# A change to a kernel

A Trainium2 kernel in raw Bass. Each change is traced through the code before it is run; then its result is given, and at the end why.

## The inputs

From the reference program:

~~~python
D_MODEL = 1024
BATCH = 1
SEQ = 512
DEPTH = 2
GRID_W = 64
CTX_LEN = 256
EPS = 1e-6
F32 = jnp.float32
N_EVEN = (DEPTH + 1) // 2
N_ODD = DEPTH // 2
SSD_HEADS = 16
SSD_HEAD_DIM = 64
SSD_INNER = SSD_HEADS * SSD_HEAD_DIM
SSD_GROUPS = 2
SSD_R = SSD_HEADS // SSD_GROUPS
SSD_STATE = 128
SSD_BC = SSD_GROUPS * SSD_STATE
SSD_CHUNK = 128
DT_MIN = 1e-3
DT_MAX = 1e-1
MLSTM_HEADS = 4
MLSTM_QK_DIM = 128
MLSTM_V_DIM = 256
MLSTM_QK = MLSTM_HEADS * MLSTM_QK_DIM
MLSTM_INNER = MLSTM_HEADS * MLSTM_V_DIM
MLSTM_CHUNK = 128
CONV_K = 3
CONV_CH = SSD_INNER + 2 * SSD_BC + 2 * MLSTM_QK
CONV_SPLITS = (SSD_INNER, SSD_BC, SSD_BC, MLSTM_QK, MLSTM_QK)
EVEN_SPLITS = (CONV_CH, SSD_INNER, MLSTM_INNER, MLSTM_INNER, 2 * SSD_HEADS, 2 * MLSTM_HEADS, 2 * MLSTM_HEADS)
EVEN_PROJ = sum(EVEN_SPLITS)
EVEN_MIX = SSD_INNER + MLSTM_INNER
ATT_HEAD_DIM = 64
SWA_HEADS = 8
SWA_KV_HEADS = 2
DENSE_HEADS = 8
DENSE_KV_HEADS = 2
WINDOW = 128
BLOCK = 128
ROPE_THETA = 10000.0
N_GROUPS = 4
~~~

The reference program's inputs, by name, type and shape:

~~~text
x: float32 [1, 512, 1024]
c: float32 [1, 1024]
ctx: float32 [1, 256, 1024]
c_ctx: float32 [1024]
ada_w: float32 [2, 1024, 6144]
ada_b: float32 [2, 6144]
norm1_w: float32 [2, 1024]
norm2_w: float32 [2, 1024]
ev_w_in: float32 [1, 1024, 5680]
ev_conv_w: float32 [1, 3, 2560]
ev_conv_b: float32 [1, 2560]
ev_dt_bias: float32 [1, 2, 16]
ev_a_log: float32 [1, 2, 16]
ev_d_skip: float32 [1, 16]
ev_ssd_norm_w: float32 [1, 1024]
ev_ig_bias: float32 [1, 2, 4]
ev_fg_bias: float32 [1, 2, 4]
ev_mlstm_norm_w: float32 [1, 1024]
ev_w_out: float32 [1, 2048, 1024]
od_w_in: float32 [1, 1024, 1536]
od_sink: float32 [1, 8]
od_q_norm_w: float32 [1, 64]
od_k_norm_w: float32 [1, 64]
od_w_out: float32 [1, 1024, 1024]
moe_w_group: float32 [2, 1024, 4]
moe_w_expert: float32 [2, 1024, 16]
moe_w_gate: float32 [2, 4, 4, 1024, 256]
moe_w_up: float32 [2, 4, 4, 1024, 256]
moe_w_down: float32 [2, 4, 4, 256, 1024]
final_norm_w: float32 [1024]
~~~

## The kernel

This version passes the check below. Parts that the changes do not touch are left out, as marked.

~~~python
from contextlib import ExitStack
import numpy as np
import concourse.bass as bass
from concourse import mybir
from concourse.alu_op_type import AluOpType as ALU
F32 = mybir.dt.float32
BF16 = mybir.dt.bfloat16
I32 = mybir.dt.int32
ACT = mybir.ActivationFunctionType
AX = mybir.AxisListType
P = 128
D = 1024
KD = D // P
# ... lines 14 to 31 left out
def wait_alone(eng, sem, value, passed):
    eng.wait_ge(sem, value)
    eng.sem_inc(passed, 1)
# ... lines 35 to 73 left out
def phase_front(kit):
    nc, A, consts, aT = kit.nc, kit.A, kit.consts, kit.aT
    with ExitStack() as st:
        sb = lambda n, s, d=F32: st.enter_context(nc.sbuf_tensor(f"fr_{n}", s, d))
        ps = lambda n, s: st.enter_context(nc.psum_tensor(f"fr_{n}", s, F32))
# ... lines 79 to 86 left out
        S = lambda n: kit.sem("fr_" + n)
# ... lines 88 to 92 left out
        ss_ready, rs_half, rs_ready, xn_ready, x_turned, act_out, dve_out = (
            S(n) for n in ("ss_ready", "rs_half", "rs_ready", "xn_ready", "x_turned", "act_out", "dve_out"))
# ... lines 95 to 115 left out
        def _(act):
# ... lines 117 to 139 left out
            for T in range(NT):
                act.wait_ge(x_turned, T + 1)
# ... lines 142 to 149 left out
        def _(dve):
# ... lines 151 to 161 left out
            for T in range(NT):
                dve.wait_ge(x_turned, T + 1)
# ... lines 164 to 175 left out
        def _(pe):
# ... lines 177 to 181 left out
            for T in range(NT):
# ... lines 183 to 188 left out
                last.then_inc(x_turned, 1)
# ... lines 190 to 202 left out
        last = nc.tensor.matmul(out[32 * j:32 * j + 32, :], ccol[:, k, :], w[:, j * BANK:(j + 1) * BANK],
                                start=(k == 0), stop=(k == KD - 1))
# ... lines 205 to 233 left out
    kit.w_tail = scope.enter_context(kit.nc.sbuf_tensor("ie_w_tail", [P, KD, TAILW], F32))
    kit.w_conv = [scope.enter_context(kit.nc.sbuf_tensor(f"ie_w_conv{h}", [P, KD, 2 * P], F32)) for h in range(2)]
    kit.tail_clear, kit.tail_loaded = kit.sem("ie_tail_clear"), kit.sem("ie_tail_loaded")
    kit.w_loaded = [kit.sem(f"ie_w_loaded{h}") for h in range(2)]
# ... lines 238 to 245 left out
    kit.clear_first, kit.load_first = clear_first, load_first
def phase_in_even(kit):
# ... lines 248 to 262 left out
    with ExitStack() as st:
# ... lines 264 to 293 left out
        S = lambda n: kit.sem("ie_" + n)
# ... lines 295 to 307 left out
        kit.z_stored = z_stored = [S(f"z_stored{s}") for s in range(4)]
# ... lines 309 to 325 left out
        def gates(dve, V, ch):
# ... lines 327 to 333 left out
            def chunks(x):
                return x[:, :].rearrange("r (t q) -> r t q", q=P)
# ... lines 336 to 346 left out
            dve.sem_inc(act_needs, 1)
# ... lines 348 to 391 left out
            ch(TT(chunks(r["f"]), sc["tot"][:, :].unsqueeze(2).to_broadcast([NDT, NT, P]), chunks(r["ac"]), ALU.subtract))
            ch(TT(chunks(g["bf"]), gc["min"][:, :].unsqueeze(2).to_broadcast([NML, NT, P]), chunks(g["M"]), ALU.subtract))
            ch(TT(chunks(g["bb"]), chunks(g["g"]), gc["end"][:, :].unsqueeze(2).to_broadcast([NML, NT, P]), ALU.subtract))
            ch(TT(gc["end2"][:, :], gc["min"][:, :], gc["end"][:, :], ALU.subtract))
            dve.sem_inc(act_needs, 1)
# ... lines 397 to 544 left out
        def _(pool):
# ... lines 546 to 568 left out
            for s in range(4):
                pool.sem_inc(stage_free[s], 1)
            kit.retire("fr_")
            for m in range(GROUPS):
# ... lines 573 to 575 left out
                if 2 <= m < GROUPS - 2:
                    pool.wait_ge(z_stored[(m - 2) % 4], (m - 2) // 4 * 16 + 16)
                    pool.sem_inc(stage_free[(m - 2) % 4], 1)
        @block.scalar
        def _(act):
# ... lines 581 to 615 left out
            for s in range(4):
                act.sem_inc(z_taken[s], 1)
            zvo_out(act)
        @block.vector
        def _(dve):
            V = nc.vector
            ch = Chain(dve, chain_v)
            for _n in range(2):
                dve.sem_inc(u_free, 1)
                dve.sem_inc(tok_ready, 1)
# ... lines 626 to 629 left out
            def taps(p):
                h = p % 2
                for t in range(2):
# ... lines 633 to 643 left out
                    dve.sem_inc(u_free, 1)
# ... lines 645 to 690 left out
    after = kit.room5[:, 2 * (NT + 1) * D:RING * SLOT]
    kit.room, kit.beside = after[:, 0:20 * TOK], after[:, 20 * TOK:20 * TOK + 2 * BANK]
# ... lines 693 to 699 left out
    kit.rc_tiles = {n: [part(*shape) for _d in range(2)] for n, shape in (
        ("bcq", (12, P)), ("xb", (SSD_HEADS * SSD_P + SSD_GROUPS * SSD_STATE,)), ("kt", (ML_HEADS, ML_QK)), ("v1", (ML_HEADS, ML_V + 1)),
        ("mt", (SSD_HEADS, P)), ("pt", (ML_HEADS, P)), ("qw", (ML_HEADS, P)))}
    kit.rc_loaded = {n: [kit.sem(f"rc_{n}_loaded{d}") for d in range(2)] for n in kit.rc_tiles}
# ... lines 704 to 713 left out
def phase_recurrent(kit):
# ... lines 715 to 725 left out
    with ExitStack() as st:
        sb = lambda n, s: st.enter_context(nc.sbuf_tensor(f"rc_{n}", s, F32))
        two = lambda n, s: [sb(f"{n}{d}", s) for d in range(2)]
        ps = lambda n, s: st.enter_context(nc.psum_tensor(f"rc_{n}", s, F32))
# ... lines 730 to 740 left out
        S = lambda n: kit.sem("rc_" + n)
# ... lines 742 to 750 left out
        y_last, kit.wr_loaded = S("y_last"), S("wr_loaded")
        first_skip, first_gated, first_squared, first_mean, first_root = (
            S(n) for n in ("first_skip", "first_gated", "first_squared", "first_mean", "first_root"))
        kit.first_loaded = first_loaded = S("first_loaded")
# ... lines 755 to 933 left out
        def _(pe):
            MM = nc.tensor.matmul
            def scores(n):
# ... lines 937 to 941 left out
                for g in range(SSD_GROUPS):
                    MM(ps_s[:, BANK + g * P:BANK + (g + 1) * P], bcq[d][:, g, :], bcq[d][:, 2 + g, :], start=True, stop=True)
                for h in range(ML_HEADS):
                    last = MM(ps_s[:, h * P:(h + 1) * P], bcq[d][:, 8 + h, :], bcq[d][:, 4 + h, :], start=True, stop=True)
                last.then_inc(scores_ready, 1)
            def step(n):
                d = n % 2
                if n >= 2:
# ... lines 950 to 953 left out
                    for g in range(SSD_GROUPS):
                        last = MM(ps_a[:, g * BANK:(g + 1) * BANK], bcq[d][:, 2 + g, :], hst[d][:, g * QUARTER:(g + 1) * QUARTER, :], start=True, stop=True)
# ... lines 956 to 961 left out
                    for h in range(ML_HEADS):
                        MM(ps_n[:, h, 0:NV1], qw[d][:, h, :], cst[d][:, h, :], start=True, stop=False)
# ... lines 964 to 969 left out
                for h in range(ML_HEADS):
                    last = MM(ps_n[:, h, 0:NV1], pt[d][:, h, :], v1[d][:, h, :], start=(n < 2), stop=True)
# ... lines 972 to 977 left out
                for h in range(SSD_HEADS):
                    if h % QUARTER == 0:
                        pe.wait_ge(mt_ready, n * SSD_GROUPS + h // QUARTER + 1)
                    last = MM(ps_a[:, h * SSD_P:(h + 1) * SSD_P], mt[d][:, h, :], xdt[d][:, h, :], start=True, stop=True)
# ... lines 982 to 988 left out
                for g in range(SSD_GROUPS):
                    last = MM(ps_a[:, g * BANK:(g + 1) * BANK], xb[d][:, HD + g * P:HD + (g + 1) * P], xde[d][:, g * QUARTER:(g + 1) * QUARTER, :], start=True, stop=True)
# ... lines 991 to 993 left out
                for h in range(ML_HEADS):
                    last = MM(ps_n[:, h, 0:NV1], kw[d][:, h, :], v1[d][:, h, :], start=True, stop=True)
# ... lines 996 to 1099 left out
def phase_out(kit, layer, sources, w_out, K, h_out):
# ... lines 1101 to 1110 left out
    with ExitStack() as st:
        sb = lambda n, s, d=F32: st.enter_context(nc.sbuf_tensor(f"po{layer}_{n}", s, d))
        ps = lambda n, s: st.enter_context(nc.psum_tensor(f"po{layer}_{n}", s, F32))
        w = kit.room5[:, 2 * (NT + 1) * D:RING * SLOT].rearrange("p (k d) -> p k d", d=D) if even else None
        gate, sc2, sh2 = ([sb(f"{n}{s}", [P, D]) for s in range(len(sources))] for n in ("gate", "sc2", "sh2"))
# ... lines 1116 to 1137 left out
        S = lambda n: kit.sem(f"po{layer}_" + n)
# ... lines 1139 to 1146 left out
        kit.t_stored = t_stored
# ... lines 1148 to 1197 left out
        def _(pool):
# ... lines 1199 to 1201 left out
            for s, (src, tile0, n_src, cond) in enumerate(sources):
                for dst, c, sem in ((gate[s], 2, gate_loaded[s]), (sc2[s], 4, mod_loaded[s]), (sh2[s], 3, mod_loaded[s])):
# ... lines 1204 to 1240 left out
        def _(act):
            ACTV = nc.scalar.activation
            def prepare(n):
# ... lines 1244 to 1255 left out
                act.sem_inc(ss_ready, 1)
# ... lines 1257 to 1297 left out
        def _(dve):
# ... lines 1299 to 1307 left out
            def scale(n, sums):
# ... lines 1309 to 1320 left out
                dve.sem_inc(in_free, 1)
# ... lines 1322 to 1324 left out
            def gates(n, c):
# ... lines 1326 to 1332 left out
                TT(n1[:, cols], ps_y[:, cols], gate[s][:, cols], ALU.mult).then_inc(gated, 1)
# ... lines 1334 to 1351 left out
            def fold_router():
                dve.wait_ge(cols_turned, 1)
                ch(V.tensor_copy(vcol[:, :, :].rearrange("p v k -> p (v k)"), ps_r[:, 32:32 + NV * KD]))
                dve.sem_inc(cols_out, 1)
# ... lines 1356 to 1362 left out
                dve.sem_inc(part_ready, 1)
            def take_shift():
                dve.wait_ge(part_summed, 1)
                ch(V.tensor_copy(shift[:, :, :].rearrange("p s n -> p (s n)"), ps_r[:, BANK - 20 * len(sources):BANK]))
                dve.sem_inc(cols_out, 1)
# ... lines 1368 to 1372 left out
            if even:
                dve.sem_inc(mix_ready, 1)
                dve.sem_inc(in_free, 1)
# ... lines 1376 to 1504 left out
NGRP, EPG, FF = 4, 4, 256
NEXP = NGRP * EPG
# ... lines 1507 to 1510 left out
class Places:
    def __init__(self, tiles, fixed, strips, order, ring):
# ... lines 1513 to 1517 left out
        self.last = {q: (len(self.items) - 1 - self.items[::-1].index(q)) // LANES for q in order}
# ... lines 1519 to 1521 left out
        self.before = {q: order[i - RING] if i >= RING else None for i, q in enumerate(order)}
        self.whole = ring[len(order) % RING]
        self.times = [len([q for q in order if self.slot[q] == s]) for s in range(RING)]
        self.ends = [max(self.last[q] for q in order if self.slot[q] == s) for s in range(RING)]
# ... lines 1526 to 1534 left out
PLACES = [Places(NT, 2, [5, 5, 2, 5, 5, 4, 4, 4, 3, 3, 3, 2, 2, 2, 2, 1], [0, 4, 1, 5, 13, 12, 10, 3, 7, 6, 9, 15, 11, 14, 8, 2], [0, 4, 1, 2, 3]),
# ... lines 1536 to 1544 left out
def host_route():
# ... lines 1546 to 1552 left out
    for layer, places in enumerate(PLACES):
        at = NROUTE + 3 * NEXP * layer
        r[:, at:at + NEXP] = [(places.fixed - e) * (1 << 18) if e < places.fixed else NEXP - 1 - e for e in range(NEXP)]
        r[:, at + NEXP:at + 2 * NEXP] = places.base
        r[:, at + 2 * NEXP:at + 3 * NEXP] = [LANE * n for n in places.strips]
    return r
def route_stage(kit, layer, tile0, N, st, ps_one, ps_two):
    nc, consts = kit.nc, kit.consts
    NQ, NE = 2 * N, NCK + 1
    places = PLACES[layer]
# ... lines 1563 to 1583 left out
    S = lambda n: kit.sem(f"rt{layer}_" + n)
    exp_asked, exp_given, chosen, counted, spread, placed, given, listed = (
        S(n) for n in ("exp_asked", "exp_given", "chosen", "counted", "spread", "placed", "given", "listed"))
    slots_ready, named, chain_v = S("slots_ready"), S("named"), S("chain_v")
    ids0_ready, hot0_ready, first_listed, first_ready, planned, weighed = (
        S(n) for n in ("ids0_ready", "hot0_ready", "first_listed", "first_ready", "planned", "weighed"))
    kit.planned, kit.weighed = planned, weighed
    def sync(sp):
        for tiles_stored in kit.t_stored:
            sp.wait_ge(tiles_stored, 16 * (N // 2))
        for piece in range(EARLY[layer], 3 * places.fixed):
# ... lines 1595 to 1598 left out
        for i, q in enumerate(places.order[:RING]):
# ... lines 1600 to 1602 left out
            if q >= places.fixed:
                e = sp.value_load(kit.plan[0:1, q:q + 1], min_val=0, max_val=NEXP - 1)
                kit.load_gu(sp, e, places.slot[q])
                kit.load_d(sp, e, places.slot[q])
# ... lines 1607 to 1646 left out
    def vector(dve):
# ... lines 1648 to 1660 left out
        dve.sem_inc(exp_asked, 1)
# ... lines 1662 to 1673 left out
        dve.sem_inc(exp_asked, 1)
# ... lines 1675 to 1686 left out
        STT(kit.slots_in[:, 0:1], first[:, 1:2], float(P), first[:, 0:1], ALU.mult, ALU.add).then_inc(first_ready, 1)
# ... lines 1688 to 1691 left out
        ch(V.tensor_copy(kit.plan[:, 0:NEXP], ident[:, :]))
        dve.sem_inc(named, 1)
# ... lines 1694 to 1703 left out
        ch(TS(shift[:, :], shift[:, :], float(P), float(P * places.passes), ALU.mult, ALU.add))
# ... lines 1705 to 1712 left out
            ch(TT(full[a][:, :, :], full[a][:, :, :], slots[:, :, :], ALU.mult))
            ch(RED(posf[:, :, a], full[a][:, :, :], AX.X, ALU.add))
        pos = posf[:, :, :].rearrange("p n a -> p (n a)")
        ch(TT(past[:, :, :], pos.unsqueeze(2).to_broadcast([P, NQ, NE]), tab[:, R_EDGE:R_EDGE + NE].unsqueeze(1).to_broadcast([P, NQ, NE]), ALU.is_ge))
        dve.sem_inc(spread, 1)
        ch(RED(reach[:, :], past[:, :, :], AX.X, ALU.add))
        ch(STT(row[:, :], reach[:, :], -float(P), pos, ALU.mult, ALU.add))
        TT(row_hot[:, :, :], tab[:, R_ROW:R_ROW + P].unsqueeze(1).to_broadcast([P, NQ, P]), row[:, :].unsqueeze(2).to_broadcast([P, NQ, P]), ALU.is_equal).then_inc(placed, 1)
        ch(TT(cmp[:, :, :], tab[:, R_NUM:R_NUM + MAXGEN].unsqueeze(2).to_broadcast([P, MAXGEN, NEXP]),
              end[:, :].unsqueeze(1).to_broadcast([P, MAXGEN, NEXP]), ALU.is_ge))
        ch(RED(cexp[:, :], cmp[:, :, :], AX.X, ALU.add))
        ch(TS(cexp[:, :], cexp[:, :], float(NEXP - 1), None, ALU.min))
        ch(V.tensor_copy(kit.plan[:, NEXP:NEXP + MAXGEN], cexp[:, :]))
        dve.wait_ge(listed, 1)
        ch(V.tensor_copy(sums[:, :, :], ps_list[:, 0:2 * NE].rearrange("p (a c) -> p a c", a=2)))
        ch(TT(split[:, :, :], sums[:, :, 0:NCK], sums[:, :, 1:NE], ALU.subtract))
        ch(STT(split[:, 0, :], split[:, 1, :], float(P), split[:, 0, :], ALU.mult, ALU.add))
        V.tensor_copy(kit.slots_in[:, 1:NCK], split[:, 0, 1:NCK]).then_inc(slots_ready, 1)
        ch(V.tensor_copy(kit.plan[:, NEXP + MAXGEN:NEXP + MAXGEN + 1], end[:, NEXP - 1:NEXP]))
        ch(V.tensor_copy(kit.pos[:, 0:N, :], posf[:, :, :]))
        dve.sem_inc(planned, 1)
    def weigh(dve):
        V = nc.vector
        TT, TS, RED = V.tensor_tensor, V.tensor_scalar, V.tensor_reduce
        ch = kit.route_chain
        dve.wait_ge(exp_given, 2)
        ch(RED(pg[:, :, 0], ex[:, :, :], AX.X, ALU.add))
        ch(TS(m1[:, :, :], e2[:, :, :], 1.0, None, ALU.add))
        ch(TT(pg[:, :, :], pg[:, :, :], m1[:, :, :], ALU.mult))
        ch(V.reciprocal(kit.wts[:, 0:N, 0:1], pg[:, :, :]))
        TT(kit.wts[:, 0:N, 1:2], kit.wts[:, 0:N, 0:1], e2[:, :, :], ALU.mult).then_inc(weighed, 1)
    return {"sync": sync, "gpsimd": gpsimd, "scalar": scalar, "tensor": tensor, "vector": vector, "weigh": weigh}
SLOT = 3 * KD * FF
def begin_weights(kit, layer):
    A = kit.A
    GU = 2 * KD * FF
    kit.wgu = [kit.slot[s][:, 0:GU].rearrange("p (c k f) -> p c k f", c=2, k=KD) for s in range(RING)]
    kit.wd = [kit.slot[s][:, GU:GU + FF // P * D].rearrange("p (k d) -> p k d", d=D) for s in range(RING)]
    kit.wgu_loaded, kit.wd_loaded = ([kit.sem(f"ex{layer}_{n}{j}") for j in range(RING)] for n in ("wgu_loaded", "wd_loaded"))
    kit.w_views = [A[n][layer].rearrange("g e (p k) f -> (g e) p k f", p=P) for n in ("moe_w_gate", "moe_w_up", "moe_w_down")]
    def load_c(sp, e, s, c):
        sp.dma_start(kit.wgu[s][:, c, :, :], kit.w_views[c][bass.ds(e, 1)].rearrange("a p k f -> p (a k) f")).then_inc(kit.wgu_loaded[s], 16)
    def load_gu(sp, e, s):
        for c in range(2):
            load_c(sp, e, s, c)
    def load_d(sp, e, s):
        sp.dma_start(kit.wd[s][:, :, :], kit.w_views[2][bass.ds(e, 1)].rearrange("a p k f -> p (a k) f")).then_inc(kit.wd_loaded[s], 16)
    kit.load_c, kit.load_gu, kit.load_d = load_c, load_gu, load_d
def load_early(kit, sp, layer, piece):
    q, c = piece // 3, piece % 3
    if c < 2:
        kit.load_c(sp, q, PLACES[layer].slot[q], c)
    else:
        kit.load_d(sp, q, PLACES[layer].slot[q])
def begin_experts(kit, layer, scope):
    nc = kit.nc
    kit.xg = [scope.enter_context(nc.sbuf_tensor(f"ex{layer}_xg{j}", [P, D], F32)) for j in range(2)]
    kit.x_loaded = [kit.sem(f"ex{layer}_x_loaded{j}") for j in range(2)]
    def gather_pass(pool, c):
        pool.indirect_dma_start(out=kit.xg[c % 2][:, :], out_offset=None, in_=kit.t,
                                in_offset=bass.IndirectOffsetOnAxis(ap=kit.slots_in[:, c:c + 1], axis=0)).then_inc(kit.x_loaded[c % 2], 16)
    kit.gather_pass = gather_pass
def phase_experts(kit, layer, tile0, N):
    nc, A, consts = kit.nc, kit.A, kit.consts
    places = PLACES[layer]
    NP = places.passes
    WHOLE = places.whole
    WB = NP % 2
    times, slot, nth = places.times, places.slot, places.nth
    held = [len([c for c in range(NP) if c % 2 == s]) for s in range(2)]
    with ExitStack() as st:
        sb = lambda n, s, d=F32: st.enter_context(nc.sbuf_tensor(f"ex{layer}_{n}", s, d))
        ps = lambda n, s: st.enter_context(nc.psum_tensor(f"ex{layer}_{n}", s, F32))
        two = lambda n, s, d=F32: [sb(f"{n}{j}", s, d) for j in range(2)]
        wgu, wd, xg = kit.wgu, kit.wd, kit.xg
        xT, hid, hT, y = two("xT", [P, KD, P]), two("hid", [P, FF]), two("hT", [P, FF // P, P]), two("y", [P, D])
        idx, root = sb("idx", [P, 1], I32), sb("root", [P, 1])
        ps_gu = [ps(f"ps_gu{j}", [P, 2, FF]) for j in range(2)]
        ps_h, ps_x, ps_d = ps("ps_h", [P, 2, FF]), ps("ps_x", [P, KD, P]), ps("ps_d", [P, D])
        S = lambda n: kit.sem(f"ex{layer}_" + n)
# ... lines 1793 to 1799 stand in the diff
        def chunks(eng):
            eng.wait_ge(kit.planned, 1)
            return eng.value_load(kit.plan[0:1, NEXP + MAXGEN:NEXP + MAXGEN + 1], min_val=1, max_val=MAXGEN)
        @block.sync
        def _(sp):
            route["sync"](sp)
            for i, (q, part) in enumerate(places.loads):
                e = sp.value_load(kit.plan[0:1, q:q + 1], min_val=0, max_val=NEXP - 1)
                if part == 0:
                    sp.wait_ge(gu_ready, places.last[places.before[q]] + 1)
                    kit.load_gu(sp, e, slot[q])
                else:
                    sp.wait_ge(d_ready, places.last[places.before[q]] + 1)
                    kit.load_d(sp, e, slot[q])
                if i == 9:
                    if layer == 0:
# ... lines 1816 to 1825 stand in the diff
            if layer == 0:
                for s in kit.odd_slots:
                    sp.wait_ge(d_ready, places.ends[s] + 1)
                kit.load_odd(sp)
            else:
                kit.final["sync"](sp)
# ... lines 1832 to 1847 stand in the diff
                for t in range(NT - CT):
                    kit.gather_final(pool, t)
        @block.tensor
        def _(pe):
            MM, TR = nc.tensor.matmul, nc.tensor.transpose
            def turn_x(c, s, loaded):
                pe.wait_ge(x_loaded[s], loaded)
                for k in range(KD):
                    last = TR(ps_x[:, k, :], xg[s][:, k * P:(k + 1) * P], consts[:, 0:P])
                last.then_inc(x_turned, 1)
            def turn_pass(c):
                if c:
                    pe.wait_ge(xT_act, c)
                    if c > 1:
                        pe.wait_ge(xT_dve, c - 1)
                turn_x(c, c % 2, c // 2 * 16 + 16)
            def gate_up(c):
                s = c % 2
                pe.wait_ge(xT_act, c + 1)
                if c:
                    pe.wait_ge(xT_dve, c)
                mine = places.items[c * LANES:(c + 1) * LANES]
                for q in sorted(set(mine)):
                    if places.first[q] == c:
                        pe.wait_ge(wgu_loaded[slot[q]], 32 * nth[q])
                for k in range(KD):
                    for j, q in enumerate(mine):
                        rows = slice(j * LANE, (j + 1) * LANE)
                        last = MM(ps_gu[s][rows, :, :], xT[s][:, k, rows], wgu[slot[q]][:, :, k, :], start=(k == 0), stop=(k == KD - 1))
                last.then_inc(gu_ready, 1)
            def turn_h(c, s):
                pe.wait_ge(hid_ready, c + 1)
                for k in range(FF // P):
                    last = TR(ps_h[:, s, k * P:(k + 1) * P], hid[s][:, k * P:(k + 1) * P], consts[:, 0:P])
                last.then_inc(h_turned, 1)
            def down(c):
                s = c % 2
                mine = places.items[c * LANES:(c + 1) * LANES]
                for q in sorted(set(mine)):
                    if places.first[q] == c:
                        pe.wait_ge(wd_loaded[slot[q]], 16 * nth[q])
                pe.wait_ge(hT_ready, c + 1)
                if c:
                    if layer == 0:
                        pe.wait_ge(y_act, c)
                    pe.wait_ge(y_dve, c)
                for h in range(2):
                    for k in range(FF // P):
                        for j, q in enumerate(mine):
                            rows = slice(j * LANE, (j + 1) * LANE)
# ... lines 1898 to 1903 stand in the diff
            turn_pass(1)
# ... lines 1905 to 1924 stand in the diff
                if layer == 0:
                    pe.wait_ge(y_act, i + NP)
                pe.wait_ge(y_dve, i + NP)
                for h in range(2):
                    for k in range(FF // P):
                        last = MM(ps_d[:, h * BANK:(h + 1) * BANK], hT[WB][:, k, :], wd[WHOLE][:, k, h * BANK:(h + 1) * BANK],
                                  start=(k == 0), stop=(k == FF // P - 1))
# ... lines 1932 to 1937 stand in the diff
                act.wait_ge(x_turned, c + 1)
                half = KD if whole else KD // 2
                nc.scalar.copy(xT[s][:, 0:half, :], ps_x[:, 0:half, :]).then_inc(xT_act, 1)
            def gate(c, s):
                act.wait_ge(gu_ready, c + 1)
                nc.scalar.activation(hid[s][:, :].rearrange("p (k q) -> p k q", q=P), ps_gu[s][:, 0, :].rearrange("p (q k) -> p k q", q=P), ACT.Silu).then_inc(silu_ready, 1)
            def give(c, s, stored):
                act.wait_ge(d_ready, c + 1)
                if layer == 0:
                    if stored is not None:
                        act.wait_ge(y_stored[s], stored)
                    nc.scalar.copy(y[s][:, 0:BANK], ps_d[:, 0:BANK]).then_inc(y_act, 1)
                    act.wait_ge(y_act, c + 1)
                act.wait_ge(y_dve, c + 1)
                act.dma_start(kit.y[bass.ds(c * P, P), :], y[s][:, :]).then_inc(y_stored[s], 16)
            route["scalar"](act)
            take_x(0, 0, whole=True)
# ... lines 1955 to 1973 stand in the diff
            if layer:
                kit.final["scalar"](act)
        @block.vector
        def _(dve):
            V = nc.vector
            def take_x(c, s):
                dve.wait_ge(x_turned, c + 1)
                V.tensor_copy(xT[s][:, KD // 2:KD, :], ps_x[:, KD // 2:KD, :]).then_inc(xT_dve, 1)
            def gate(c, s):
                turned = hid[s][:, :].rearrange("p (k q) -> p k q", q=P)
                dve.wait_ge(silu_ready, c + 1)
                V.tensor_tensor(turned, turned, ps_gu[s][:, 1, :].rearrange("p (q k) -> p k q", q=P), ALU.mult).then_inc(hid_ready, 1)
            def take_h(c, s):
                dve.wait_ge(h_turned, c + 1)
                V.tensor_copy(hT[s][:, :, :], ps_h[:, s, :].rearrange("p (k q) -> p k q", q=P)).then_inc(hT_ready, 1)
            def give(c, s, stored):
                dve.wait_ge(d_ready, c + 1)
                if stored is not None:
                    dve.wait_ge(y_stored[s], stored)
                if layer == 0:
                    V.tensor_copy(y[s][:, BANK:D], ps_d[:, BANK:D]).then_inc(y_dve, 1)
                else:
                    V.tensor_tensor(y[s][:, :], ps_d[:, :], kit.fgate[:, :], ALU.mult).then_inc(y_dve, 1)
            route["vector"](dve)
            gate(0, 0)
            take_x(1, 1)
            route["weigh"](dve)
# ... lines 2001 to 2017 stand in the diff
    nc, A = kit.nc, kit.A
    sb = lambda n, s: scope.enter_context(nc.sbuf_tensor(f"fn_{n}", s, F32))
    kit.fx, kit.fgate, kit.fw = sb("x", [P, NT - CT, D]), sb("gate", [P, D]), sb("w", [P, D])
    over = kit.room5[:, 2 * SLOT:4 * SLOT].rearrange("p (a t d) -> p a t d", a=3, d=D)
    kit.fya, kit.fyb, kit.fxn = over[:, 0, :, :], over[:, 1, :, :], over[:, 2, :, :]
    kit.fx_loaded, kit.frow_loaded = kit.sem("fn_x_loaded"), kit.sem("fn_row_loaded")
    kit.fya_loaded, kit.fyb_loaded = ([kit.sem(f"fn_{n}{t}") for t in range(NT - CT)] for n in ("ya_loaded", "yb_loaded"))
    def load_first(sp):
        sp.dma_start(kit.fgate[:, :], kit.mod[0, 11 * D:12 * D].partition_broadcast(P)).then_inc(kit.frow_loaded, 16)
        sp.dma_start(kit.fw[:, :], A["final_norm_w"].partition_broadcast(P)).then_inc(kit.frow_loaded, 16)
    def load_rows(sp):
        sp.dma_start(kit.fx[:, :, :], kit.h_mid[CTX:TOK, :].rearrange("(t p) d -> p t d", p=P)).then_inc(kit.fx_loaded, 16)
    def gather_rows(pool, t):
        for a, (dst, loaded) in enumerate(((kit.fya, kit.fya_loaded), (kit.fyb, kit.fyb_loaded))):
            pool.indirect_dma_start(out=dst[:, t, :], out_offset=None, in_=kit.y,
                                    in_offset=bass.IndirectOffsetOnAxis(ap=kit.pos[:, t, a:a + 1], axis=0)).then_inc(loaded[t], 16)
    kit.load_final_row, kit.load_final, kit.gather_final = load_first, load_rows, gather_rows
def last_stage(kit, st):
    nc = kit.nc
    N = NT - CT
    x, fw = kit.fx, kit.fw
    sb = lambda n, s: st.enter_context(nc.sbuf_tensor(f"fn_{n}", s, F32))
    ya, yb, xn = kit.fya, kit.fyb, kit.fxn
    junk, ss, rs = sb("junk", [P, D]), sb("ss", [P, N]), sb("rs", [P, N])
    S = lambda n: kit.sem("fn_" + n)
    ya_loaded, yb_loaded = kit.fya_loaded, kit.fyb_loaded
    first_scaled, summed, h_ready, squared, mean_ready, rs_ready, xn_ready, stored, warm = (
        S(n) for n in ("first_scaled", "summed", "h_ready", "squared", "mean_ready", "rs_ready", "xn_ready", "stored", "warm"))
    def scalar(act):
        ACTV = nc.scalar.activation
        def scale_first(t):
            act.wait_ge(ya_loaded[t], 16)
            ACTV(ya[:, t, :], ya[:, t, :], ACT.Copy, scale=kit.wts[:, t, 0:1]).then_inc(first_scaled, 1)
        def square(t):
            act.wait_ge(h_ready, t + 1)
            if t:
                act.wait_ge(squared, t)
            ACTV(junk[:, :], x[:, t, :], ACT.Square, accum_out=ss[:, t:t + 1]).then_inc(squared, 1)
            act.wait_ge(mean_ready, 2 * t + 2)
            nc.scalar.sqrt(rs[:, t:t + 1], ss[:, t:t + 1]).then_inc(rs_ready, 1)
        nc.scalar.sqrt(junk[:, 0:1], kit.wts[:, 0, 0:1]).then_inc(warm, 1)
        act.wait_ge(warm, 1)
        scale_first(0)
        for t in range(N):
            if t + 1 < N:
                scale_first(t + 1)
            square(t)
    def vector(dve):
        V = nc.vector
        TT, TS, STT = V.tensor_tensor, V.tensor_scalar, V.scalar_tensor_tensor
        def add(t):
            dve.wait_ge(first_scaled, t + 1)
            dve.wait_ge(yb_loaded[t], 16)
            STT(ya[:, t, :], yb[:, t, :], kit.wts[:, t, 1:2], ya[:, t, :], ALU.mult, ALU.add).then_inc(summed, 1)
            dve.wait_ge(summed, t + 1)
            if t == 0:
                dve.wait_ge(kit.fx_loaded, 16)
            TT(x[:, t, :], x[:, t, :], ya[:, t, :], ALU.add).then_inc(h_ready, 1)
        def norm(t):
            dve.wait_ge(squared, t + 1)
            TS(ss[:, t:t + 1], ss[:, t:t + 1], 1.0 / D, EPS, ALU.mult, ALU.add).then_inc(mean_ready, 1)
            dve.wait_ge(mean_ready, 2 * t + 1)
            V.reciprocal(ss[:, t:t + 1], ss[:, t:t + 1]).then_inc(mean_ready, 1)
            dve.wait_ge(rs_ready, t + 1)
            STT(xn[:, t, :], x[:, t, :], rs[:, t:t + 1], fw[:, :], ALU.mult, ALU.mult).then_inc(xn_ready, 1)
        for t in range(N):
            add(t)
            if t:
                norm(t - 1)
        norm(N - 1)
    def sync(sp):
        for t in range(N):
            sp.wait_ge(xn_ready, t + 1)
            sp.dma_start(kit.out[0][t * P:(t + 1) * P, :], xn[:, t, :]).then_inc(stored, 16)
        sp.wait_ge(stored, 16 * N)
    kit.final = {"scalar": scalar, "vector": vector, "sync": sync}
HD, HEADS, KVH = 64, 8, 2
QKV = 1536
HALF_W = 768
NR = HEADS + KVH
# ... lines 2098 to 2106 left out
def begin_in_odd(kit, scope):
    nc, A = kit.nc, kit.A
    sb = lambda n, s: scope.enter_context(nc.sbuf_tensor(f"io_{n}", s, F32))
    kit.od_w = kit.room5[:, 2 * SLOT:4 * SLOT].rearrange("p (k n) -> p k n", n=QKV)
    kit.odd_slots = (2, 3)
    kit.wn_row, kit.rope = sb("wn_row", [P, 2, HD]), sb("rope", [P, NT - CT, NROPE])
    kit.cya, kit.cyb = [sb("ya0", [P, D])], [sb("yb0", [P, D])]
    kit.cx, kit.cgate = [sb(f"x{j}", [P, D]) for j in range(3)], [sb(f"gate{s}", [P, D]) for s in range(2)]
    S = lambda n: kit.sem("io_" + n)
    kit.od_loaded, kit.small_loaded, kit.gate_loaded = [S(f"od_loaded{c}") for c in range(3)], S("small_loaded"), S("gate_loaded")
    kit.cx_loaded, kit.cy_loaded = ([S(f"{n}{j}") for j in range(3)] for n in ("cx_loaded", "cy_loaded"))
# ... lines 2118 to 2134 left out
    def gather_rows(pool, n):
        for a, dst in enumerate((kit.cya, kit.cyb)):
            pool.indirect_dma_start(out=dst[n % 3][:, :], out_offset=None, in_=kit.y,
                                    in_offset=bass.IndirectOffsetOnAxis(ap=kit.pos[:, n, a:a + 1], axis=0)).then_inc(kit.cy_loaded[n % 3], 16)
    kit.load_odd_small, kit.load_odd_later, kit.gather_odd = load_small, load_later, gather_rows
    kit.load_odd = load_first
def phase_in_odd(kit):
    nc, A, consts, proj, qT, kT = kit.nc, kit.A, kit.consts, kit.proj, kit.qT, kit.kT
    w, wn_row, rope, x, gate = kit.od_w, kit.wn_row, kit.rope, kit.cx, kit.cgate
    RING = len(x)
    with ExitStack() as st:
        sb = lambda n, s, d=F32: st.enter_context(nc.sbuf_tensor(f"io_{n}", s, d))
        ps = lambda n, s: st.enter_context(nc.psum_tensor(f"io_{n}", s, F32))
# ... lines 2148 to 2163 left out
        S = lambda n: kit.sem("io_" + n)
# ... lines 2165 to 2212 left out
        def _(pe):
            MM, TR = nc.tensor.matmul, nc.tensor.transpose
            def turn_x(n):
                pe.wait_ge(xn_ready, n + 1)
                if n:
                    pe.wait_ge(act_out, n)
                    pe.wait_ge(dve_out, n)
                for k in range(KD):
                    last = TR(ps_x[:, k, :], xn[n % RING][:, k * P:(k + 1) * P], consts[:, 0:P])
                last.then_inc(turned, 1)
            def product(c, T, n):
# ... lines 2224 to 2234 left out
                for k in range(KD):
                    lhsT = aT[T % 2][:, k, :]
                    if c == KV:
                        if T < CT and k == KD // 2:
                            turn_x(T + 1)
                        last = MM(ps_kv(T)[:, :].rearrange("p (a n) -> p a n", a=2), lhsT,
                                  w[:, k, :].rearrange("p (a n) -> p a n", a=2)[:, :, 512:768], start=(k == 0), stop=(k == KD - 1))
                    else:
                        at = 0 if c == QS else HALF_W
                        last = MM(ps_w[c][:, :], lhsT, w[:, k, at:at + 512], start=(k == 0), stop=(k == KD - 1))
# ... lines 2245 to 2259 left out
            turn_x(0)
            for T in range(NT):
# ... lines 2262 to 2264 left out
                if CT <= T < NT - 1:
                    turn_x(T + 1)
# ... lines 2267 to 2272 left out
        def _(act):
# ... lines 2274 to 2290 left out
            def take_x(n):
                cond = 1 if n < CT else 0
                act.wait_ge(turned, n + 1)
                for k in range(KD // 2):
                    last = ACTV(aT[n % 2][:, k, :], ps_x[:, k, :], ACT.Identity, scale=kit.scale1[:, cond, 1, k:k + 1],
                                bias=kit.mcol[:, cond, 1, 0, k:k + 1])
                last.then_inc(act_out, 1)
            norm(0)
            scale_first(1)
            take_x(0)
            norm(1)
            for T in range(NT):
                if T < CT:
                    take_x(T + 1)
# ... lines 2305 to 2311 left out
                if CT <= T < NT - 1:
                    take_x(T + 1)
# ... lines 2314 to 2325 left out
        def _(dve):
# ... lines 2327 to 2330 left out
            def norm(n):
# ... lines 2332 to 2336 left out
                TT(ya[j][:, :], ya[j][:, :], gate[s][:, :], ALU.mult).then_inc(summed, 1)
# ... lines 2338 to 2343 left out
            def take_x(n):
                cond = 1 if n < CT else 0
                dve.wait_ge(turned, n + 1)
                for k in range(KD // 2, KD):
                    last = TS(aT[n % 2][:, k, :], ps_x[:, k, :], kit.scale1[:, cond, 1, k:k + 1],
                              kit.mcol[:, cond, 1, 0, k:k + 1], ALU.mult, ALU.add)
                last.then_inc(dve_out, 1)
# ... lines 2351 to 2392 left out
            take_x(0)
# ... lines 2394 to 2396 left out
            for T in range(NT):
                if T < CT:
                    take_x(T + 1)
                if T + 2 < NT:
                    norm(T + 2)
                if CT <= T < NT - 1:
                    take_x(T + 1)
                rotate(T)
            take_k(NT - 1)
def phase_attention(kit):
# ... lines 2407 to 2418 left out
    with ExitStack() as st:
        sb = lambda n, s, d=F32: st.enter_context(nc.sbuf_tensor(f"at_{n}", s, d))
        ps = lambda n, s: st.enter_context(nc.psum_tensor(f"at_{n}", s, F32))
# ... lines 2422 to 2431 left out
        S = lambda n: kit.sem("at_" + n)
# ... lines 2433 to 2474 left out
        def _(pe):
            MM, TR = nc.tensor.matmul, nc.tensor.transpose
# ... lines 2477 to 2484 left out
            def scores(g):
# ... lines 2486 to 2496 left out
                for a, b, key in parts:
                    for u in range(2):
                        rows = slice(u * HD, (u + 1) * HD)
                        last = MM(ps_s[u][:, a:b], qT[rows, i, kind * 4 + j, :], key[rows, :], start=True, stop=True)
# ... lines 2501 to 2510 left out
            def weigh(b, part):
# ... lines 2512 to 2519 left out
                for t in part:
                    for u in range(2):
                        at = kind * HALF_W + 640 + u * HD
                        last = MM(ps_o[u * HD:(u + 1) * HD, :], proj[:, tiles[t], at:at + HD], pT[b % 2][u][:, t, :, :].rearrange("p j q -> p (j q)"),
# ... lines 2524 to 2530 left out
            def spread_rec(b):
# ... lines 2532 to 2535 left out
                for j in range(4):
                    last = MM(bank[:, j * P:(j + 1) * P], sel[:, j, :, :].rearrange("k u x -> k (u x)"), rec_t[:, :], start=True, stop=True)
# ... lines 2538 to 2662 left out
def program(nc, A, out):
    with ExitStack() as stack:
        kit = Kit(nc, A, out, stack)
        kit.mod = kit.dram("mod", [2, DEPTH * 6 * D])
        kit.feat, kit.tokc, kit.zvo = kit.dram("feat", [NCH, P, TOK]), kit.dram("tokc", [TOK, CONV_CH]), kit.dram("zvo", [TOK, ZVO])
        kit.ac_rows, kit.M_rows, kit.w_rows = kit.dram("ac_rows", [NDT, TOK]), kit.dram("M_rows", [NML, TOK]), kit.dram("w_rows", [NML, TOK])
        kit.cd_rows, kit.sd_rows = kit.dram("cd_rows", [NDT, NT]), kit.dram("sd_rows", [NML, NT])
        kit.h_mid, kit.h_next, kit.t = (kit.dram(n, [TOK, D]) for n in ("h_mid", "h_next", "t"))
        kit.y = kit.dram("y", [MAXCH * P, D])
        kit.logits, kit.wts = kit.keep("logits", [P, NT, 20]), kit.keep("wts", [P, NT, 2])
        kit.pos, kit.plan = kit.keep("pos", [P, NT, 2], I32), kit.keep("plan", [P, NEXP + MAXGEN + 1], I32)
        kit.slots_in = kit.keep("slots_in", [P, NCK], I32)
        kit.tab, kit.strict_b, kit.ones_b = kit.keep("tab", [P, NROUTE]), kit.keep("strict_b", [P, P], BF16), kit.keep("ones_b", [P, P], BF16)
        kit.wr = kit.keep("wr", [P, KD, 20])
        kit.room5 = kit.keep("room5", [P, RING * SLOT])
        kit.slot = [kit.room5[:, s * SLOT:(s + 1) * SLOT] for s in range(RING)]
# ... lines 2679 to 2741 left out
~~~

## The check

Each version is built for the chip and then run in the instruction-level simulator with its race detector on. The run must end, and the outputs must be finite and agree with the reference within bounds. A version can fail by a data race, a semaphore race, a deadlock, NaN or inf, wrong values, a read of memory that it has not written, or a refusal by the build. The simulator fills memory that was never written with NaN and refuses most reads of bytes that still belong to an earlier tile.

## Change 1, to the kernel above

~~~diff
--- before.py
+++ after.py
@@ -1793,7 +1793,6 @@
         passed, whole_free = S("passed"), S("whole_free")
         route = route_stage(kit, layer, tile0, N, st, ps_d[:, 0:BANK], ps_d[:, BANK:D])
         wgu_loaded, wd_loaded, x_loaded, y_stored = kit.wgu_loaded, kit.wd_loaded, kit.x_loaded, [S(f"y_stored{j}") for j in range(2)]
-        all_stored = S("all_stored")
         idx_ready, gu_ready, silu_ready, hid_ready, x_turned, xT_act, xT_dve, h_turned, hT_ready, d_ready, y_act, y_dve = (
             S(n) for n in ("idx_ready", "gu_ready", "silu_ready", "hid_ready", "x_turned", "xT_act", "xT_dve", "h_turned", "hT_ready", "d_ready", "y_act", "y_dve"))
         block = st.enter_context(nc.Block())
@@ -1816,10 +1815,13 @@
                         kit.load_odd_small(sp)
                     else:
                         kit.load_final(sp)
+            e = sp.value_load(kit.plan[0:1, NEXP:NEXP + 1], min_val=0, max_val=NEXP - 1)
+            sp.wait_ge(gu_ready, places.ends[WHOLE] + 1)
+            kit.load_gu(sp, e, WHOLE)
             sp.wait_ge(d_ready, places.ends[WHOLE] + 1)
-            sp.sem_inc(whole_free, 1)
+            kit.load_d(sp, e, WHOLE)
             with sp.Fori(0, chunks(sp)) as i:
-                e = sp.value_load(kit.plan[0:1, bass.ds(i + NEXP, 1)], min_val=0, max_val=NEXP - 1)
+                e = sp.value_load(kit.plan[0:1, bass.ds(i + (NEXP + 1), 1)], min_val=0, max_val=NEXP - 1)
                 sp.wait_ge(whole_free, i + 1)
                 kit.load_gu(sp, e, WHOLE)
                 kit.load_d(sp, e, WHOLE)
@@ -1832,16 +1834,18 @@
         @block.gpsimd
         def _(pool):
             route["gpsimd"](pool)
-            for c in range(2, NP):
+            for c in range(2, NP + 1):
                 pool.wait_ge(x_turned, c - 1)
                 kit.gather_pass(pool, c)
-            with pool.Fori(0, chunks(pool)) as i:
-                pool.wait_ge(x_turned, i + NP)
-                nc.gpsimd.tensor_copy(idx[:, :], kit.slots_in[:, bass.ds(i + NP, 1)]).then_inc(idx_ready, 1)
+            n = chunks(pool)
+            with pool.Fori(0, n) as i:
+                pool.wait_ge(x_turned, i + (NP + 1))
+                nc.gpsimd.tensor_copy(idx[:, :], kit.slots_in[:, bass.ds(i + (NP + 1), 1)]).then_inc(idx_ready, 1)
                 wait_alone(pool, idx_ready, i + 1, passed)
                 pool.indirect_dma_start(out=xg[WB][:, :], out_offset=None, in_=kit.t,
                                         in_offset=bass.IndirectOffsetOnAxis(ap=idx[:, 0:1], axis=0)).then_inc(x_loaded[WB], 16)
-            pool.wait_ge(all_stored, 1)
+            wait_alone(pool, y_stored[WB], n * 16 + held[WB] * 16, passed)
+            pool.wait_ge(y_stored[1 - WB], held[1 - WB] * 16)
             if layer == 0:
                 kit.gather_odd(pool, 0)
             else:
@@ -1898,6 +1902,13 @@
                             last = MM(ps_d[rows, h * BANK:(h + 1) * BANK], hT[s][:, k, rows], wd[slot[q]][:, k, h * BANK:(h + 1) * BANK],
                                       start=(k == 0), stop=(k == FF // P - 1))
                 last.then_inc(d_ready, 1)
+            def whole_gate_up(i):
+                pe.wait_ge(xT_act, i + (NP + 1))
+                pe.wait_ge(xT_dve, i + NP)
+                pe.wait_ge(wgu_loaded[WHOLE], i * 32 + (times[WHOLE] * 32 + 32))
+                for k in range(KD):
+                    last = MM(ps_gu[WB][:, :, :], xT[WB][:, k, :], wgu[WHOLE][:, :, k, :], start=(k == 0), stop=(k == KD - 1))
+                last.then_inc(gu_ready, 1)
             kit.turn_first = lambda: turn_pass(0)
             route["tensor"](pe)
             gate_up(0)
@@ -1905,20 +1916,13 @@
             for c in range(NP):
                 if c + 1 < NP:
                     gate_up(c + 1)
+                else:
+                    whole_gate_up(0)
                 turn_h(c, c % 2)
-                if c + 2 < NP:
+                if c + 2 <= NP:
                     turn_pass(c + 2)
                 down(c)
             with pe.Fori(0, chunks(pe)) as i:
-                pe.wait_ge(xT_act, i + NP)
-                pe.wait_ge(xT_dve, i + (NP - 1))
-                turn_x(None, WB, i * 16 + (held[WB] * 16 + 16))
-                pe.wait_ge(xT_act, i + (NP + 1))
-                pe.wait_ge(xT_dve, i + NP)
-                pe.wait_ge(wgu_loaded[WHOLE], i * 32 + (times[WHOLE] * 32 + 32))
-                for k in range(KD):
-                    last = MM(ps_gu[WB][:, :, :], xT[WB][:, k, :], wgu[WHOLE][:, :, k, :], start=(k == 0), stop=(k == KD - 1))
-                last.then_inc(gu_ready, 1)
                 turn_h(i + NP, WB)
                 pe.wait_ge(wd_loaded[WHOLE], i * 16 + (times[WHOLE] * 16 + 16))
                 pe.wait_ge(hT_ready, i + (NP + 1))
@@ -1932,6 +1936,10 @@
                 last.then_inc(d_ready, 1)
                 pe.wait_ge(d_ready, i + (NP + 1))
                 pe.sem_inc(whole_free, 1)
+                pe.wait_ge(xT_act, i + (NP + 1))
+                pe.wait_ge(xT_dve, i + NP)
+                turn_x(None, WB, i * 16 + (held[WB] * 16 + 32))
+                whole_gate_up(i + 1)
         @block.scalar
         def _(act):
             def take_x(c, s, whole=False):
@@ -1955,19 +1963,14 @@
             gate(0, 0)
             take_x(1, 1)
             for c in range(NP):
-                if c + 1 < NP:
-                    gate(c + 1, (c + 1) % 2)
-                if c + 2 < NP:
+                gate(c + 1, (c + 1) % 2)
+                if c + 2 <= NP:
                     take_x(c + 2, c % 2)
                 give(c, c % 2, c // 2 * 16 if c >= 2 else None)
-            n = chunks(act)
-            with act.Fori(0, n) as i:
-                take_x(i + NP, WB)
-                gate(i + NP, WB)
+            with act.Fori(0, chunks(act)) as i:
                 give(i + NP, WB, i * 16 + held[WB] * 16)
-            wait_alone(act, y_stored[WB], n * 16 + held[WB] * 16, passed)
-            act.wait_ge(y_stored[1 - WB], held[1 - WB] * 16)
-            act.sem_inc(all_stored, 1)
+                take_x(i + (NP + 1), WB)
+                gate(i + (NP + 1), WB)
             act.wait_ge(kit.weighed, 1)
             if layer == 0:
                 nc.scalar.sqrt(root[:, :], kit.wts[:, 0, 0:1])
@@ -2001,17 +2004,16 @@
             if layer:
                 dve.wait_ge(kit.frow_loaded, 32)
             for c in range(NP):
-                if c + 1 < NP:
-                    gate(c + 1, (c + 1) % 2)
+                gate(c + 1, (c + 1) % 2)
                 take_h(c, c % 2)
-                if c + 2 < NP:
+                if c + 2 <= NP:
                     take_x(c + 2, c % 2)
                 give(c, c % 2, c // 2 * 16 if c >= 2 else None)
             with dve.Fori(0, chunks(dve)) as i:
-                take_x(i + NP, WB)
-                gate(i + NP, WB)
                 take_h(i + NP, WB)
                 give(i + NP, WB, i * 16 + held[WB] * 16)
+                take_x(i + (NP + 1), WB)
+                gate(i + (NP + 1), WB)
             if layer:
                 kit.final["vector"](dve)
 def begin_final(kit, scope):
~~~

### Trace

1. Hunks in order.
- `all_stored` is removed.
- Sync: a first whole-pass load stands before the loop. `load_gu` follows `gu_ready`, `load_d` follows `d_ready`. Loop trip i now loads the expert at `plan[NEXP+1+i]`.
- GpSimd: gathers run to c=NP. The loop gathers column i+NP+1 and the waits on `y_stored` move here.
- Tensor: `whole_gate_up` is new. The peeled loop turns pass NP and computes its gate/up. Each whole trip finishes pass NP+i, then turns and multiplies pass NP+i+1.
- Scalar and vector: `gate` and `take_x` are shifted one pass ahead in the same way.

2. Passes in layer 0: the strips add to 5+5+2+5+5+4+4+4+3+3+3+2+2+2+2+1 = 52. If a pass holds four lanes (the definition is left out), NP=13, WB=1, held[1]=6, held[0]=7. `whole = ring[16 % 5]` = ring[1] = slot 4. Let n be the chunk count, at least 1.

3. Does `x_loaded` count correctly? Pass 13 goes to xg[1] by `gather_pass(pool, 13)`. `turn_pass(13)` waits 13//2*16+16 = 112, and passes 1,3,...,13 give 7 gathers, 112. Loop trip 0 gathers pass 14 into xg[1], and `held[WB] * 16 + 32` = 128 matches. The gather overwrites xg[1] after `x_turned >= i+14`, which is the turn of pass 13+i. The counts agree at i=0, i=1 (144), and at n-1.

4. ps_x and xT: `turn_pass(13)` waits xT_act 13 and xT_dve 12, the copies of pass 12. Trip i waits xT_act i+14 and xT_dve i+13 before turning pass 14+i. `take_x(i+14)` overwrites xT[1]. Its wait x_turned >= i+15 comes from a turn issued after `whole_gate_up(i)`, and matmuls finish in program order, so the reader is done. Scalar reads KD 0:4 and vector 4:8, separate 2 KiB banks.

5. Can ps_gu[1] or hid[1] be overwritten early? `whole_gate_up(0)` writes ps_gu[1] after `turn_h(11)`, which waited hid_ready 12, so both readers of pass 11 are finished. Trip i writes ps_gu[1] again after `turn_h(i+13)` waited hid_ready i+14. Scalar writes hid[1] for pass i+14 only after gu_ready i+15, behind that transpose on the tensor queue. The reuse holds.

6. ps_h, hT and ps_d: `turn_h(13)` follows `down(12)`, which waited hT_ready 13, so the vector read of the other half of the ps_h bank is finished. In trip 1 the previous down has the same wait. ps_d is guarded by y_act and y_dve at i+NP, the evacuation of pass NP+i-1. No collision appears.

7. Is `plan[NEXP]` written before the new early `value_load`? The wait on `planned` now comes later, in `chunks(sp)`. The column is written through `ch(V.tensor_copy(kit.plan[:, NEXP:NEXP + MAXGEN], cexp[:, :]))`. The sync engine has already run all `places.loads`, whose last gate/up load waits on `gu_ready` for an expert far along the order. `gate_up(1)` itself waits `xT_dve >= 1`, and vector's `take_x(1, 1)` comes after all of `route["vector"]`. A gu_ready of 2 or more therefore orders the read after the write.

8. Weights of slot 4: `load_gu` waits gu_ready ends+1 and touches only the gate/up part. `load_d` waits d_ready ends+1. PE's wait for pass NP is times*32+32, the first extra load. Trip 0 of sync waits whole_free 1, which PE gives after d_ready 14, beyond both uses of the slot. Loop values follow 1 for 1, with no wait missing for reuse inside the phase.

9. Is there a cycle? `whole_gate_up(0)` precedes `down(12)` on PE. The gate/up load before it needs only gu_ready, and the earlier `load_d` waits concern predecessors' last passes. Vector's `gate(13)` precedes `take_h(12)`, while PE issues its gate/up before `turn_h(12)`. In the loop, scalar gives pass 13+i before taking 14+i, matching PE. No cycle closes.

10. Extra indices at the last trip: i=n-1 reads plan[NEXP+n] and slots_in[NP+n]. For n below MAXGEN the expert is clamped by `ALU.min` to 15. With n=MAXGEN the plan column is the chunk count itself, still inside the tile. slots_in has NCK columns; NCK and MAXGEN are left out, so the upper bound cannot be formed. This remains a smaller doubt about bounds.

11. Stores: pool waits n*16+96 on y_stored[1] and 112 on y_stored[0]. Scalar stores passes 13..13+n-1 to index 1, giving 6+n stores. The waits are complete, so removing `all_stored` loses no order for the final gathers.

12. Who consumes the lookahead of the last trip? With n=1, trip 0 of sync issues `load_gu` and `load_d` for pass 14.
- gate/up: `whole_gate_up(1)` waits times*32+64, which covers it.
- xg: `turn_x` waits 128, which covers it.
- wd: PE's highest waits are `i * 16 + (times[WHOLE] * 16 + 16)` for i=0..n-1, whose maximum is times*16+16n. Down loads issued come to times+n+1, so the final value is times*16+16n+16.

The last `load_d`, a write to wd[4] with its `then_inc(kit.wd_loaded[s], 16)`, is waited on by nobody. In the old order n loads met n waits.

13. Does a later action cover it? The gate/up wait belongs to other DMAs. `kit.load_odd(sp)` is a later DMA from sync, but the Trainium skill's DMA page says completion is not FIFO per issuing engine and that a second DMA does not order the first. An engine joining at the block end has only issued it. The semaphore is per layer, and earlier phases' semaphores are given back, as `kit.retire("fr_")` shows. The retirement of `ex0_` is in unseen lines. If it clears wd_loaded[4], no wait on that semaphore orders the pending increments with the clear. Layer 1 also reloads the ring in room5, where no wait on wd_loaded[4] orders the write itself with the new one.

14. The vector increment of hid_ready for pass NP+n is also unconsumed, but it is an engine instruction and the end of the block can order it. The unwaited DMA differs.

15. Weighing: the pipeline inside the phase holds on every count. What stands out is the last down-weight DMA, with 16 increments no wait covers. The semaphore side would be met first, at the retirement or reuse of wd_loaded[4], ahead of a write race on slot 4 in layer 1. The unseen retirement and the slots_in bound leave doubt. The forecast is a semaphore race.

Verdict before the run: it fails with a semaphore race (chance of passing: 40 in 100).

### Result

The version failed with a data race.

~~~text
RaceCondition: Single-core race (core 0)
WRITE(room5) without proper synchronization with prior op WRITE(room5) that updates ex0_wd_loaded4_152 to 80, but this WRITE only waited on ex0_wd_loaded4_152 >= 64 since its last clear or decrement (1 increments before that are not counted). The prior op is SDMA packets on HWDGE queue of SP (qSPDynamicHW) engines 0,1,2,3,4,5,6,7,8,9,10,11,12,13,14,15 (#311 on engine 0).
Prior Instruction I-5575 :  SP DMACopy out=[dt.float32@room5_set+28672:[[30720, 128], [1, 2048]], R64[SP_bcreg0_lo:SP_bcreg0_hi]] in=[dt.float32@in_moe_w_down_dram_set:R[SP_tmp_5571][[2048, 128], [1, 2048]], R64[SP_bcreg0_lo:SP_bcreg0_hi]] queue=qSPDynamicHW mode=Copy oob_is_err=True cce_op=AluOpType.bypass single_packet=False ant_dge_precooked=True  update:S[ex0_wd_loaded4_152]+=16
Current Instruction I-7579 : ACT Activation wait:S[io_h_ready_271]>=1 out=[dt.float32@room5_set+28672:[[30720, 128], [1, 1024]], dt.float32@io_css_set:[[6, 128], [1, 1]]] in=[dt.float32@io_x0_set:[[1024, 128], [1, 1024]], 0, 1, 0] func=ActivationFunctionType.Square  update:S[io_sq_ready_272]++1
~~~

## Trying a fix

Step 12 found it: the write is the last lookahead `load_d`, at 4*6144+4096 = 28672. With three ring loads and n=1, it reaches 80; PE waits for 64. A repair needs a wait for 80; inside PE's trip, `gu_ready` also carries it to ACT.

~~~diff
--- before.py
+++ after.py
@@ -1940,4 +1940,5 @@
                 pe.wait_ge(xT_dve, i + NP)
                 turn_x(None, WB, i * 16 + (held[WB] * 16 + 32))
+                pe.wait_ge(wd_loaded[WHOLE], i * 16 + (times[WHOLE] * 16 + 32))
                 whole_gate_up(i + 1)
         @block.scalar
~~~

Trip i now waits for the down load that sync issues after `whole_free` i+1, which PE has already given, so no cycle closes. The next load follows the next `whole_free`, after this wait. The last trip covers count 80, and `gu_ready` passes the order to the scalar `gate`. The lookahead's gate/up and gather already have waits. Remaining doubts are layer 1's left-out ring and column bounds, and the block end's order for the last `hid_ready`. Chance of passing: 80 in 100.

The patched version passed the check.

The run confirms that the added tail wait removes the race; the patched version was not run on a chip. It cures the fault and keeps the whole lookahead. It gives up one overlap: `whole_gate_up(i + 1)` now waits for that pass's down weights too. A wait just after it, still inside the trip, would leave those matmuls free, but `gu_ready` would then no longer carry the order to ACT. The order would have to come from the end of the block, whose code is not printed, and that form was not run. "three ring loads and n=1" fits the message, but the split rests on the left-out slot map.

## Why change 1 failed

The deciding rule, from the Trainium skill's DMA page, is that data is known to have landed only when the semaphore's full completion count has been awaited. Before the change each whole-pass down load met one wait ahead of its matmuls, which protected slot 4. The chip lacks that order too. Whether late bytes would spoil a result is unclear, since the use of the Square's output is not printed.

The trace in hindsight. Step 12 found the exact fault. Step 15 went wrong in ranking it. It put a clear of `wd_loaded[4]` first, which step 13 had supposed from `kit.retire("fr_")`, though no printed line retires `ex0_`. An increment ordered after the wait that does not count it is safe as far as that wait goes, and sync issues the last load only after `whole_free`, which PE gives after that wait.

The printed code supports the memory side better: `kit.room5` is kept for the whole program, and `begin_weights` makes semaphores per layer over the same `kit.slot[s]`; here nothing orders the Square, a later writer of those bytes, after the unawaited DMA. The trace took layer 1's reload of the ring for the conflicting write, but the message names the Square of the `io_` phase.

Step 8 holds for what it claims, the reuse of slot 4 inside the phase; it does not cover the last load. The forecast semaphore race did not appear in either run. The patched version keeps column i+NP+1 of `slots_in`, the doubt of step 10, and passed the check, though the bound itself is still not printed.

To carry over. When a loop is shifted to load one pass ahead, count DMA starts against the highest wait for each semaphore separately, last trip included. An unawaited DMA races with any later read or write of the bytes it fills, in the same phase or a later one, that nothing orders after its full count.
